# A change to a kernel

A Trainium2 kernel in Tile for eight cores. Each change is traced through the code before it is run; then its result is given, and at the end why.

## The inputs

From the reference program:

~~~python
D_MODEL = 1024
BATCH = 1
SEQ = 1024
DEPTH = 1
MIX_WIDTH = D_MODEL
RET_HEADS = 4
RET_DK = MIX_WIDTH // (2 * RET_HEADS)
RET_DV = MIX_WIDTH // (2 * RET_HEADS)
RET_WIDTH = RET_HEADS * RET_DV
RET_CHUNK = 128
DIFF_HEADS = 4
DIFF_DQK = MIX_WIDTH // (4 * DIFF_HEADS)
DIFF_DV = 2 * DIFF_DQK
DIFF_WIDTH = DIFF_HEADS * DIFF_DV
Q_BLOCK = 128
IN_SPLITS = [RET_HEADS * RET_DK, RET_HEADS * RET_DK, RET_WIDTH, RET_WIDTH,
             DIFF_HEADS * 2 * DIFF_DQK, DIFF_HEADS * 2 * DIFF_DQK, DIFF_WIDTH]
IN_COLS = sum(IN_SPLITS)
IN_OFFSETS = [int(o) for o in np.cumsum(IN_SPLITS)[:-1]]
PEER_HEADS = 8
PEER_TOPK = 16
N_KEYS = 128
N_EXPERTS = N_KEYS * N_KEYS
PEER_DQ = 256
PEER_TOKEN_BLOCK = 128
RMS_EPS = 1e-6
NEG_INF = -1e30
kernel_name = "hybrid_retnet_diffattn_peer"
_drawn_inputs = setup_float32
def setup_float32(seed: int = 0) -> dict:
    key = jax.random.key(0)
    ks = jax.random.split(key, 13)
    f = jnp.float32
    x = jax.random.normal(ks[0], (BATCH, SEQ, D_MODEL), f)
    norm_mix_g = 1.0 + 0.02 * jax.random.normal(ks[1], (DEPTH, D_MODEL), f)
    w_in = jax.random.normal(ks[2], (DEPTH, D_MODEL, IN_COLS), f) * D_MODEL ** -0.5
    diff_lambda = 0.1 * jax.random.normal(ks[3], (DEPTH, 4, DIFF_DQK), f)
    diff_subln_g = 1.0 + 0.02 * jax.random.normal(ks[4], (DEPTH, DIFF_DV), f)
    w_out = jax.random.normal(ks[5], (DEPTH, MIX_WIDTH, D_MODEL), f) * MIX_WIDTH ** -0.5
    norm_ffn_g = 1.0 + 0.02 * jax.random.normal(ks[6], (DEPTH, D_MODEL), f)
    peer_wq = jax.random.normal(ks[7], (DEPTH, D_MODEL, PEER_HEADS * PEER_DQ), f) * D_MODEL ** -0.5
    peer_subkeys = jax.random.normal(ks[8], (DEPTH, PEER_HEADS, 2, N_KEYS, PEER_DQ // 2), f) * (PEER_DQ // 2) ** -0.5
    peer_u = jax.random.normal(ks[9], (DEPTH, N_EXPERTS, D_MODEL), f) * D_MODEL ** -0.5
    peer_v = jax.random.normal(ks[10], (DEPTH, N_EXPERTS, D_MODEL), f) * PEER_TOPK ** -0.5
    final_norm_g = 1.0 + 0.02 * jax.random.normal(ks[11], (D_MODEL,), f)
    return {"x": x, "norm_mix_g": norm_mix_g, "w_in": w_in, "diff_lambda": diff_lambda,
            "diff_subln_g": diff_subln_g, "w_out": w_out, "norm_ffn_g": norm_ffn_g,
            "peer_wq": peer_wq, "peer_subkeys": peer_subkeys, "peer_u": peer_u,
            "peer_v": peer_v, "final_norm_g": final_norm_g}
def setup_float32(seed=0):
    import zlib
    import numpy as np
    out = dict(_drawn_inputs(seed))
    spreads = {}
    factors = {'diff_lambda': 7.069, 'diff_subln_g': 4.006, 'norm_ffn_g': 9.808, 'final_norm_g': 8.041}
    for name, (base, spread) in spreads.items():
        noise = np.random.default_rng([zlib.crc32(name.encode()), seed]).standard_normal(out[name].shape)
        drawn = base * np.exp(spread * noise) if base else spread * noise
        out[name] = __import__('jax').numpy.asarray(drawn.astype(out[name].dtype))
    for name, factor in factors.items():
        out[name] = (out[name] * factor).astype(out[name].dtype)
    return out
def setup_inputs():
    return {k: jnp.asarray(v).astype(jnp.bfloat16) for k, v in setup_float32(0).items()}
~~~

## The kernel

This version passes the check below. Parts that the changes do not touch are left out, as marked.

~~~python
from contextlib import ExitStack
import numpy as np
import ml_dtypes
# ... lines 4 to 9 stand in the diff
U16 = mybir.dt.uint16
OP = mybir.AluOpType
AF = mybir.ActivationFunctionType
AX = mybir.AxisListType
GROUPS = [list(range(8))]
SEG = [16 // (a + 1) for a in range(16)]
START = np.cumsum([0] + SEG)[:16]
NCAND = sum(SEG)
BIGNEG = -3.0e38
def input_shard_spec():
    return {}
# ... lines 21 to 41 stand in the diff
    iota16 = np.broadcast_to(np.arange(16)[:, None], (16, 16))
# ... lines 43 to 49 stand in the diff
        idf=np.eye(128).astype(np.float16),
        idb=np.eye(128).astype(ml_dtypes.bfloat16),
        iotax=np.broadcast_to(np.arange(128)[None, :, None], (128, 128, 16)).astype(np.float16),
        dec=np.broadcast_to(dec[None], (128, dec.size)).astype(np.float16),
    )
def kernel(tc, ins, outs):
    nc = tc.nc
    tab = {k: nc.inline_tensor(np.ascontiguousarray(v), name="tab_" + k) for k, v in _tables().items()}
    x, w_in, w_out, wq = ins["x"], ins["w_in"], ins["w_out"], ins["peer_wq"]
    out = outs[0]
    ET = mybir.EngineType
    spid = nc.sync.snap(nc.sync.partition_id())
    spar = nc.sync.snap(spid % 2)
    apid = nc.scalar.snap(nc.scalar.partition_id())
    ahead = nc.scalar.snap(apid // 2)
    V, S, G, T = nc.vector, nc.scalar, nc.gpsimd, nc.tensor
    K = 1024
    def xchg(dst, src, stream, rearrange=None, repeat=None):
        with tc.collective(replica_groups=GROUPS, shared_outs=[dst], sems=1, stream=stream) as cc:
            (recv,) = cc.sems
            inc = cc.remote_dma_broadcast_einops(dst, src, remote_sem=recv, rearrange=rearrange, repeat=repeat)
            cc.wait_inc(recv, inc, acquire=[dst])
    with ExitStack() as es:
        cst = es.enter_context(tc.sbuf_pool(name="cst", bufs=1))
        big = es.enter_context(tc.sbuf_pool(name="big", bufs=1))
        sm = es.enter_context(tc.sbuf_pool(name="sm", bufs=3))
        psA = es.enter_context(tc.psum_pool(name="psA", bufs=2))
        psB = es.enter_context(tc.psum_pool(name="psB", bufs=4))
        def bt(shape, dt, off, name):
            return big.tile(shape, dt, offset=int(off), name=name)
        def pa(shape, dt, name):
            return psA.tile(shape, dt, name=name, tag="a")
        def pb(shape, dt, name):
            return psB.tile(shape, dt, name=name, tag="b")
        idf = cst.tile([128, 128], F16, name="idf")
# ... lines 85 to 133 stand in the diff
        nc.sync.dma_start(out=gsub[:], in_=ins["diff_subln_g"][0:1, :].to_broadcast([128, 128]))
        nc.sync.dma_start(out=gffn[:], in_=ins["norm_ffn_g"][0].rearrange("(k p) -> p k", p=128), allow_slow_non_contiguous=True)
        gmf = cst.tile([128, 8], F32, name="gmf")
# ... lines 137 to 290 stand in the diff
            for kt in range(8):
                T.transpose(pt[:, kt, :], un[e1][:, kt * 128:(kt + 1) * 128], idb[:])
            if e1 % 2:
                S.activation(out=uT[e1][:], in_=pt[:], func=AF.Copy)
# ... lines 295 to 311 stand in the diff
        dl4 = dl[:].rearrange("p (a b) d -> p a b d", b=2)
        V.tensor_tensor(out=lp[:], in0=dl4[:, :, 0, :], in1=dl4[:, :, 1, :], op=OP.mult)
        V.tensor_reduce(out=lsum[:], in_=lp[:], axis=AX.X, op=OP.add)
        S.activation(out=lex[:], in_=lsum[:], func=AF.Exp)
        V.scalar_tensor_tensor(out=nlam[:], in0=lex[:, 1:2], scalar=-0.2, in1=lex[:, 0:1], op0=OP.add, op1=OP.subtract)
# ... lines 317 to 344 stand in the diff
            nc.sync.dma_start(out=wqs[:, kt, :], in_=wq[0, kt * 128:(kt + 1) * 128, :])
        vt = [bt([128, 1024], BF, 2 * K * e, f"v{e}") for e in range(16)]
        def load_v(e1):
# ... lines 348 to 355 stand in the diff
        def skpose():
            for q in range(2):
                pt = pb([128, 8, 128], BF, "pu")
                for kt in range(8):
# ... lines 360 to 376 stand in the diff
            rx = sm.tile([128, 1], F32, name="rx")
            jx = bt([128, 1024], F16, 150 * K, "jx")
            S.activation(out=jx[:], in_=x2[:], func=AF.Square, accum_out=sx[:])
            V.tensor_scalar(out=rx[:], in0=sx[:], scalar1=1.0 / 1024, scalar2=1e-6, op0=OP.mult, op1=OP.add)
            pow_rstd(rx[:], 128)
            xs2 = bt([128, 1024], F16, 148 * K, "xs2")
            xnT = cst.tile([128, 8, 128], F16, name="xnT")
            pt = [pb([128, 4, 128], F16, "pxn") for _ in range(2)]
            for q in range(2):
                V.tensor_scalar(out=xs2[:, q * 512:(q + 1) * 512], in0=x2[:, q * 512:(q + 1) * 512], scalar1=rx[:], scalar2=None, op0=OP.mult)
                for kt in range(4):
                    T.transpose(pt[q][:, kt, :], xs2[:, (4 * q + kt) * 128:(4 * q + kt + 1) * 128], idf[:])
            for q in range(2):
                V.tensor_tensor(out=xnT[:, 4 * q:4 * q + 4, :], in0=pt[q][:], in1=gff[:, 4 * q:4 * q + 4].unsqueeze(2).to_broadcast([128, 4, 128]), op=OP.mult)
            x2h = bt([128, 1024], F16, 176 * K, "x2h")
            S.activation(out=x2h[:], in_=x2[:], func=AF.Copy)
            xall = bt([128, 8, 8, 128], F16, 96 * K, "xall")
            xchg(xall[:], xnT[:], "x", repeat="R p k t -> S p R k t")
            qT = bt([128, 16, 128], F16, 160 * K, "qT")
            Sc = bt([128, 16, 128], F32, 152 * K, "Sc")
            def q_mm(g):
                ps = pb([128, 4, 128], F32, "pq")
                for j in range(4):
                    hs = g * 4 + j
                    for kt in range(8):
                        T.matmul(ps[:, j, :], wqs[:, kt, hs * 128:(hs + 1) * 128], xnT[:, kt, :], start=kt == 0, stop=kt == 7)
                V.tensor_copy(out=qT[:, g * 4:g * 4 + 4, :], in_=ps[:])
            def s_mm(g):
                ps2 = pb([128, 4, 128], F32, "pq")
                for j in range(4):
                    hs = g * 4 + j
                    T.matmul(ps2[:, j, :], qT[:, hs, :], skT[:, hs, :], start=True, stop=True)
                S.activation(out=Sc[:, g * 4:g * 4 + 4, :], in_=ps2[:], func=AF.Copy)
            q_mm(0)
            for g in range(1, 4):
                q_mm(g)
                s_mm(g - 1)
            dec = bt([128, 736], F16, 183 * K - 384, "dec")
            nc.sync.dma_start(out=dec[:], in_=tab["dec"][:, :])
            iotax = bt([128, 128, 16], F16, 183 * K + 1536 - 384, "iotax")
            nc.sync.dma_start(out=iotax[:], in_=tab["iotax"][:, :, :])
            vals = bt([128, 16, 16], F32, 180 * K, "vals")
            idxs = cst.tile([128, 16, 16], U16, name="idxs")
            cand = bt([128, 8, NCAND], F32, 181 * K, "cand")
            ctop = cst.tile([128, 8, 16], F32, name="ctop")
            cpos = cst.tile([128, 8, 16], U16, name="cpos")
            W3 = cst.tile([128, 3, 8, 16], F16, name="W3")
            WT = cst.tile([128, 3, 128], F16, name="WT")
            def topk():
                for hs in range(16):
                    S2 = sm.tile([128, 128], F32, name="S2", bufs=2)
                    V.max(out=vals[:, hs, 0:8], in_=Sc[:, hs, :])
                    V.match_replace(out=S2[:], in_to_replace=vals[:, hs, 0:8], in_values=Sc[:, hs, :], imm_value=BIGNEG)
                    V.max(out=vals[:, hs, 8:16], in_=S2[:])
                    V.max_index(out=idxs[:, hs, 0:8], in_max=vals[:, hs, 0:8], in_values=Sc[:, hs, :])
                    V.max_index(out=idxs[:, hs, 8:16], in_max=vals[:, hs, 8:16], in_values=S2[:])
                idf16 = sm.tile([128, 16, 16], F16, name="idf16", bufs=1)
# ... lines 434 to 436 left out
                for (a0, a1) in ((0, 1), (1, 2), (2, 3), (3, 4), (4, 5), (5, 8), (8, 16)):
                    n, na = SEG[a0], a1 - a0
                    o = int(START[a0])
                    V.tensor_tensor(
                        out=cand[:, :, o:o + n * na].rearrange("p h (a n) -> p h a n", a=na),
                        in0=vh[:, :, 0, a0:a1].unsqueeze(3).to_broadcast([128, 8, na, n]),
                        in1=vh[:, :, 1, 0:n].unsqueeze(2).to_broadcast([128, 8, na, n]),
                        op=OP.add)
                for h in range(8):
                    c2 = sm.tile([128, NCAND], F32, name="c2", bufs=2)
# ... lines 447 to 451 left out
                ce = sm.tile([128, 8, 16], F32, name="ce", bufs=1)
                V.tensor_tensor(out=ce[:], in0=ctop[:], in1=ctop[:, :, 0:1].to_broadcast([128, 8, 16]), op=OP.subtract)
                S.activation(out=ce[:], in_=ce[:], func=AF.Exp)
                csum = sm.tile([128, 8], F32, name="csum", bufs=1)
                V.tensor_reduce(out=csum[:], in_=ce[:], axis=AX.X, op=OP.add)
                crec = sm.tile([128, 8], F32, name="crec", bufs=1)
                V.reciprocal(out=crec[:], in_=csum[:])
                V.tensor_tensor(out=W3[:, 0, :, :], in0=ce[:], in1=crec[:].unsqueeze(2).to_broadcast([128, 8, 16]), op=OP.mult)
                pf = sm.tile([128, 8, 16], F16, name="pf", bufs=1)
                V.tensor_copy(out=pf[:], in_=cpos[:])
                d1 = sm.tile([128, 8, 15], F16, name="d1", bufs=1)
# ... lines 463 to 468 left out
                bsum = sm.tile([128, 8, 16], F16, name="bsum", bufs=1)
                isum = sm.tile([128, 8, 16], F16, name="isum", bufs=1)
                def b4(ap, n):
                    return ap.unsqueeze(1).to_broadcast([128, 8, n, 16])
                with nc.allow_low_precision("small exact integers"):
                    V.tensor_tensor(out=ge[:, :, 0:15, :], in0=pf[:].unsqueeze(2).to_broadcast([128, 8, 15, 16]), in1=b4(startx, 15), op=OP.is_ge)
                    V.tensor_tensor(out=tmp[:, :, 0:15, :], in0=ge[:, :, 0:15, :], in1=b4(dstartx, 15), op=OP.mult)
                    V.tensor_reduce(out=bsum[:], in_=tmp[:, :, 0:15, :].rearrange("p h a k -> p h k a"), axis=AX.X, op=OP.add)
                    V.tensor_tensor(out=bsum[:], in0=pf[:], in1=bsum[:], op=OP.subtract)
                    V.tensor_tensor(out=tmp[:, :, 0:15, :], in0=ge[:, :, 0:15, :], in1=d1[:].unsqueeze(3).to_broadcast([128, 8, 15, 16]), op=OP.mult)
                    V.tensor_reduce(out=isum[:], in_=tmp[:, :, 0:15, :].rearrange("p h a k -> p h k a"), axis=AX.X, op=OP.add)
                    V.tensor_tensor(out=W3[:, 1, :, :], in0=isum[:], in1=ih[:, :, 0, 0:1].to_broadcast([128, 8, 16]), op=OP.add)
                    V.tensor_tensor(out=ge[:], in0=bsum[:].unsqueeze(2).to_broadcast([128, 8, 16, 16]), in1=b4(iota16, 16), op=OP.is_equal)
                    V.tensor_tensor(out=tmp[:], in0=ge[:], in1=ih[:, :, 1, :].unsqueeze(3).to_broadcast([128, 8, 16, 16]), op=OP.mult)
                    V.tensor_reduce(out=W3[:, 2, :, :], in_=tmp[:].rearrange("p h a k -> p h k a"), axis=AX.X, op=OP.add)
            def wpose():
                ptw = pb([128, 3, 128], F16, "ptw")
                for q in range(3):
                    T.transpose(ptw[:, q, :], W3[:, q, :, :].rearrange("p h k -> p (h k)"), idf[:])
                V.tensor_copy(out=WT[:], in_=ptw[:])
            act = bt([128, 8, 16, 128], F16, 112 * K, "act")
            def u_mm(e1):
                for hf in range(2):
                    ps = pb([128, 512], F32, "pact")
                    for kt in range(8):
                        T.matmul(ps[:], uT[e1][:, kt, :], xall[:, :, kt, hf * 64:(hf + 1) * 64], start=kt == 0, stop=kt == 7)
                    S.activation(
                        out=act[:, 4 * hf:4 * hf + 4, e1, :].rearrange("p i (r t) -> p i r t", t=16),
                        in_=ps[:].rearrange("p (r i t) -> p i r t", r=8, i=4), func=AF.Gelu)
                if e1 + 4 < 16:
                    load_v(e1 + 4)
            gdst = [bt([128, 8, 16, 16], F16, (40 + 4 * i) * K, f"gdst{i}") for i in range(8)]
            orecv = [bt([128, 1024], F16, (144 + 2 * i) * K, f"orecv{i}") for i in range(8)]
            frecv = [bt([128, 1024], BF, (160 + 2 * i) * K, f"frecv{i}") for i in range(8)]
# ... lines 503 to 505 left out
            def g_mm(i):
                tsl = slice(16 * i, 16 * i + 16)
                def bc(q):
                    return WT[:, q, tsl].unsqueeze(1).to_broadcast([128, 128, 16])
                A, B = oh[0][i % 2], oh[1][i % 2]
                V.tensor_tensor(out=A[:], in0=iotax[:], in1=bc(1), op=OP.is_equal)
                V.tensor_tensor(out=A[:], in0=A[:], in1=bc(0), op=OP.mult)
# ... lines 513 to 515 left out
                for tq in range(4):
                    pg = pb([128, 4, 128], F32, "pg")
                    for tt in range(4):
                        T.matmul(pg[:, tt, :], B[:, :, tq * 4 + tt], A[:, :, tq * 4 + tt], start=True, stop=True)
                    S.activation(out=gsv[:, :, tq * 4:tq * 4 + 4], in_=pg[:].rearrange("p t e -> p e t"), func=AF.Copy)
                cc = cc_[0]
                inc = cc.remote_dma_broadcast_einops(gdst[i][:], gs[i][:], remote_sem=cc.sems[i], rearrange="R p S e t -> S p R e t")
                cc.wait_inc(cc.sems[i], inc, acquire=[gdst[i][:]])
            def v_mm(i):
                for eh in range(2):
                    av = act[:, i, eh * 8:eh * 8 + 8, :].rearrange("p e (r t) -> p e r t", t=16)
                    V.tensor_tensor(out=av, in0=av, in1=gdst[i][:, :, eh * 8:eh * 8 + 8, :].rearrange("p r e t -> p e r t"), op=OP.mult)
                po = pa([128, 1024], F32, "pv")
                for e1 in range(16):
                    for hf in range(2):
                        T.matmul(po[:, hf * 512:(hf + 1) * 512], act[:, i, e1, :], vt[e1][:, hf * 512:(hf + 1) * 512], start=e1 == 0, stop=e1 == 15)
                os_ = bt([128, 1024], F16, (96 + 2 * (i % 2)) * K, f"os{i}")
                S.activation(out=os_[:, 0:512], in_=po[:, 0:512], func=AF.Copy)
                V.tensor_copy(out=os_[:, 512:1024], in_=po[:, 512:1024])
                cc = cc_[0]
                inc = cc.remote_dma_broadcast_einops(orecv[i][:], os_[:], remote_sem=cc.sems[8 + i], rearrange="R (S a) c -> S (R a) c")
                cc.wait_inc(cc.sems[8 + i], inc, acquire=[orecv[i][:]])
            def r_mm(i):
                pf_ = pa([128, 1024], F32, "pfin")
                for hf in range(2):
                    c = slice(hf * 512, hf * 512 + 512)
                    T.matmul(pf_[:, c], selt[:], orecv[i][:, c], start=True, stop=True)
                P0 = 32 * (i // 2)
                rows = slice(P0, P0 + 32)
                ft = bt([128, 1024], F32, 100 * K, f"ft{i}")
                V.tensor_tensor(out=ft[rows, :], in0=pf_[rows, :], in1=x2h[rows, :], op=OP.add)
                sf = sm.tile([128, 1], F32, name="sf", bufs=2)
                jf = bt([128, 1024], F16, 104 * K, f"jf{i}")
                S.activation(out=jf[rows, :], in_=ft[rows, :], func=AF.Square, accum_out=sf[rows, :])
                rf = sm.tile([128, 1], F32, name="rf", bufs=2)
                V.tensor_scalar(out=rf[rows, :], in0=sf[rows, :], scalar1=1.0 / 1024, scalar2=1e-6, op0=OP.mult, op1=OP.add)
                G.tensor_tensor(out=rf[rows, :], in0=rf[rows, :], in1=negh[rows, 0:1], op=OP.pow)
                fs = bt([128, 1024], BF, (106 + 2 * (i % 2)) * K, f"fs{i}")
                V.scalar_tensor_tensor(out=fs[rows, :], in0=ft[rows, :], scalar=rf[rows, :], in1=gfin[rows, :], op0=OP.mult, op1=OP.mult)
                cc = cc_[0]
                inc = cc.remote_dma_broadcast_einops(frecv[i][:], fs[16 * i:16 * i + 16, :], remote_sem=cc.sems[16 + i], repeat="R a c -> S (R a) c")
                cc.wait_inc(cc.sems[16 + i], inc, acquire=[frecv[i][:]])
# ... lines 558 to 561 left out
            for e1 in range(1, 11):
                u_mm(e1)
# ... lines 564 to 566 left out
            with tc.collective(replica_groups=GROUPS, shared_outs=outs_, sems=24, stream="m") as cc:
                cc_[0] = cc
                for e1 in range(12, 16):
# ... lines 570 to 578 left out
~~~

## The check

Each version is built for the chip and then run in the instruction-level simulator with its race detector on. The run must end, and the outputs must be finite and agree with the reference within bounds. A version can fail by a data race, a semaphore race, a deadlock, NaN or inf, wrong values, a read of memory that it has not written, or a refusal by the build. The simulator fills memory that was never written with NaN and refuses most reads of bytes that still belong to an earlier tile. Tile gives a tile its slot at its first write; tiles of one tag take their slots in the order in which the code first writes them, while other ready work may be reordered; a deadlock over slots is found when the kernel is built.

## Change 1, to the kernel above

~~~diff
--- before.py
+++ after.py
@@ -4,6 +4,7 @@
 import concourse.bass as bass
 import concourse.tile as tile
 from concourse import mybir
+from concourse.replica_groups import get_hbm_peer
 F32 = mybir.dt.float32
 F16 = mybir.dt.float16
 BF = mybir.dt.bfloat16
@@ -21,21 +22,23 @@
 def _tables():
     r = np.arange(128)
     m = np.arange(128)
-    dmask = np.zeros((8, 128, 8, 128), np.float64)
-    causal = np.zeros((8, 128, 256), np.float32)
-    kpos = np.zeros((8, 1, 1024), np.float64)
+    dmask = np.zeros((8, 128, 2, 4, 128), np.float64)
+    causal = np.zeros((8, 128, 2, 128), np.float32)
+    causT = np.zeros((8, 128, 2, 128), np.float32)
+    kpos = np.zeros((8, 2, 1, 512), np.float64)
     for c in range(8):
         h, p = c // 2, c % 2
         lg = np.log1p(-(2.0 ** (-5.0 - h)))
+        slope = 2.0 ** (-8.0 * (h + 1) / 4)
         koff = [128 * (r // 64) + 64 * (p if u == 0 else 1 - p) + r % 64 for u in range(2)]
         qoff = 128 * (m // 64) + 64 * p + m % 64
-        for d in range(8):
-            dist = 256 * (d // 2) + qoff[None, :] - koff[d % 2][:, None]
-            dmask[c, :, (3 - d // 2) * 2 + d % 2, :] = np.where(dist >= 0, np.exp(lg * np.maximum(dist, 0)), 0.0) * 128.0 ** -0.5
-        k2 = np.concatenate(koff)
-        causal[c] = np.where(qoff[:, None] >= k2[None, :], 0.0, -1e30)
-        slope = 2.0 ** (-8.0 * (h + 1) / 4)
-        kpos[c, 0] = slope * (256 * np.arange(4)[:, None] + k2[None, :]).reshape(-1)
+        for u in range(2):
+            for d in range(4):
+                dist = 256 * d + qoff[None, :] - koff[u][:, None]
+                dmask[c, :, u, 3 - d, :] = np.where(dist >= 0, np.exp(lg * np.maximum(dist, 0)), 0.0) * 128.0 ** -0.5
+            causal[c, :, u, :] = np.where(qoff[:, None] >= koff[u][None, :], 0.0, -1e30)
+            causT[c, :, u, :] = causal[c, :, u, :].T
+            kpos[c, u, 0] = slope * (256 * np.arange(4)[:, None] + koff[u][None, :]).reshape(-1)
     sel = (np.arange(128)[:, None] % 16 == np.arange(128)[None, :] % 16)
     startx = np.broadcast_to(START[1:, None], (15, 16))
     dstartx = np.broadcast_to(np.diff(START)[:, None], (15, 16))
@@ -43,7 +46,7 @@
     dec = np.concatenate([startx.reshape(-1), dstartx.reshape(-1), iota16.reshape(-1)])
     return dict(
         dmask=dmask.astype(np.float16),
-        causal=causal.astype(ml_dtypes.bfloat16),
+        causal=np.stack([causal, causT], 2).astype(ml_dtypes.bfloat16),
         kpos=kpos.astype(np.float16),
         sel=sel.astype(np.float16),
         ones=np.ones((128, 128), np.float16),
@@ -85,49 +88,57 @@
         idb = cst.tile([128, 128], BF, name="idb")
         gmix = cst.tile([128, 8], BF, name="gmix")
         gffn = cst.tile([128, 8], BF, name="gffn")
-        xt = [bt([128, 2, 1024], BF, (96 + 4 * q) * K, f"x{q}") for q in range(4)]
+        xt = [bt([128, 2, 1024], BF, (96 + 4 * q) * K, f"x{q}") for q in range(2)]
         xv = x[0].rearrange("(i e two r) d -> e two r i d", e=2, two=2, r=64)
         def load_x(hf):
-            for u in range(2):
-                hh = spar if u == 0 else 1 - spar
-                for e in range(2):
-                    nc.sync.dma_start(
-                        out=xt[2 * hf + u][64 * e:64 * e + 64, :, :],
-                        in_=xv[e, bass.ds(hh, 1), :, 2 * hf:2 * hf + 2, :].rearrange("o r i d -> (o r) i d"))
-        win = [bt([128, 8, 128], BF, (112 + 2 * s) * K, f"win{s}") for s in range(7)]
+            for e in range(2):
+                nc.sync.dma_start(
+                    out=xt[hf][64 * e:64 * e + 64, :, :],
+                    in_=xv[e, bass.ds(spar, 1), :, 2 * hf:2 * hf + 2, :].rearrange("o r i d -> (o r) i d"))
+        win = {s: bt([128, 8, 128], BF, (112 + 2 * z) * K, f"win{s}") for z, s in enumerate((1, 5, 0, 4))}
+        wvg = bt([128, 8, 3, 128], BF, 120 * K, "wvg")
         wv = w_in[0].rearrange("(k p) (s h c) -> s p k h c", p=128, s=7, h=4)
-        def load_w(s):
-            nc.scalar.dma_start(out=win[s][:], in_=wv[s, :, :, bass.ds(ahead, 1), :].rearrange("p k o c -> p k (o c)"))
+        def load_w(s, dst):
+            nc.scalar.dma_start(out=dst, in_=wv[s, :, :, bass.ds(ahead, 1), :].rearrange("p k o c -> p k (o c)"))
         nc.sync.dma_start(out=idb[:], in_=tab["idb"][:, :])
         load_x(0)
+        load_x(1)
         nc.scalar.dma_start(out=gmix[:], in_=ins["norm_mix_g"][0].rearrange("(k p) -> p k", p=128), allow_slow_non_contiguous=True)
         for s in (1, 5, 0, 4):
-            load_w(s)
+            load_w(s, win[s][:])
+        for z, s in enumerate((2, 6, 3)):
+            load_w(s, wvg[:, :, z, :])
         nc.sync.dma_start(out=idf[:], in_=tab["idf"][:, :])
-        load_x(1)
-        for s in (2, 6, 3):
-            load_w(s)
         ones = cst.tile([128, 128], F16, name="ones")
         nc.sync.dma_start(out=ones[:], in_=tab["ones"][:, :])
-        kA = bt([128, 1024], F16, 129 * K, "kA")
-        kB = bt([128, 1024], F16, 131 * K, "kB")
+        kA = [bt([128, 512], F16, (129 + 2 * u) * K, f"kA{u}") for u in range(2)]
+        kB = [bt([128, 512], F16, (130 + 2 * u) * K, f"kB{u}") for u in range(2)]
         qA = bt([128, 512], F16, 133 * K, "qA")
         qB = bt([128, 512], F16, 134 * K, "qB")
-        G.memset(kA[64:128, :], 0.0)
-        G.memset(kB[0:64, :], 0.0)
-        G.memset(qA[64:128, :], 0.0)
-        G.memset(qB[0:64, :], 0.0)
+        for t in kA + [qA]:
+            G.memset(t[64:128, :], 0.0)
+        for t in kB + [qB]:
+            G.memset(t[0:64, :], 0.0)
         G.memset(qA[64:65, :], 1.0)
         G.memset(qB[0:1, :], 1.0)
+        for u in range(2):
+            G.memset(kA[u][96:97, :], 1.0)
+            G.memset(kB[u][32:33, :], 1.0)
         negh = cst.tile([128, 8], F32, name="negh")
         G.memset(negh[:], -0.5)
-        kpsrc = tab["kpos"][bass.ds(spid, 1), :, :].rearrange("o p j -> (o p) j")
-        nc.sync.dma_start(out=kA[64:65, :], in_=kpsrc)
-        nc.sync.dma_start(out=kB[0:1, :], in_=kpsrc)
-        dmask = bt([128, 8, 128], F16, 126 * K, "dmask")
-        nc.sync.dma_start(out=dmask[:], in_=tab["dmask"][bass.ds(spid, 1), :, :, :].rearrange("o p d m -> (o p) d m"))
-        causal = bt([128, 256], BF, 128 * K, "causal")
-        nc.sync.dma_start(out=causal[:], in_=tab["causal"][bass.ds(spid, 1), :, :].rearrange("o p j -> (o p) j"))
+        vv = [bt([128, 4, 2, 130], F16, 138 * K + 2304 * u, f"vv{u}") for u in range(2)]
+        G.memset(vv[0][:, :, :, 128:130], 1.0)
+        nmw = [cst.tile([128, 128], F16, name=f"nmw{z}") for z in range(2)]
+        for z in range(2):
+            G.memset(nmw[z][:], 0.0)
+        for u in range(2):
+            kpsrc = tab["kpos"][bass.ds(spid, 1), u, :, :].rearrange("o p j -> (o p) j")
+            nc.sync.dma_start(out=kA[u][64:65, :], in_=kpsrc)
+            nc.sync.dma_start(out=kB[u][0:1, :], in_=kpsrc)
+        causal = bt([128, 2, 2, 128], BF, 128 * K, "causal")
+        nc.sync.dma_start(out=causal[:], in_=tab["causal"][bass.ds(spid, 1), :, :, :, :].rearrange("o p z u j -> (o p) z u j"))
+        dmask = bt([128, 2, 4, 128], F16, 126 * K, "dmask")
+        nc.sync.dma_start(out=dmask[:], in_=tab["dmask"][bass.ds(spid, 1), :, :, :, :].rearrange("o p u d m -> (o p) u d m"))
         dl = cst.tile([128, 4, 64], BF, name="dl")
         nc.sync.dma_start(out=dl[:], in_=ins["diff_lambda"][0:1, :, :].to_broadcast([128, 4, 64]))
         gsub = cst.tile([128, 128], BF, name="gsub")
@@ -137,154 +148,140 @@
         V.tensor_copy(out=gmf[:], in_=gmix[:])
         def pow_rstd(dst, n):
             G.tensor_tensor(out=dst, in0=dst, in1=negh[0:n, 0:dst.shape[1]], op=OP.pow)
-        ss8 = cst.tile([128, 8], F32, name="ss8")
-        rs8 = cst.tile([128, 8], F32, name="rs8")
-        rs8h = cst.tile([128, 8], F32, name="rs8h")
-        xT = bt([128, 8, 2, 512], F16, 136 * K, "xT")
-        rB = bt([128, 1024], F32, 165 * K, "rB")
-        xT_tiles = {}
+        ss4 = cst.tile([128, 4], F32, name="ss4")
+        rs4 = cst.tile([128, 4], F32, name="rs4")
+        rs4h = cst.tile([128, 4], F32, name="rs4h")
+        xT = bt([128, 8, 512], F16, 145 * K, "xT")
+        rB = bt([128, 512], F32, 165 * K, "rB")
         def xpose(hf):
-            ps = [pa([128, 4, 512], BF, f"pt{hf}{z}") for z in range(2)]
+            ps = [pa([128, 4, 2, 128], BF, f"pt{hf}{z}") for z in range(2)]
+            for j in range(2):
+                for kt in range(8):
+                    T.transpose(ps[kt // 4][:, kt % 4, j, :], xt[hf][:, j, kt * 128:(kt + 1) * 128], idb[:])
+            for kt in range(8):
+                dst = xT[:, kt, hf * 256:(hf + 1) * 256].rearrange("p (j m) -> p j m", j=2)
+                if kt % 2 == 0:
+                    V.tensor_scalar(out=dst, in0=ps[kt // 4][:, kt % 4, :, :], scalar1=gmf[:, kt:kt + 1], scalar2=None, op0=OP.mult)
+                else:
+                    S.activation(out=dst, in_=ps[kt // 4][:, kt % 4, :, :], func=AF.Copy, scale=gmf[:, kt:kt + 1])
+        def norms():
             for j in range(4):
-                i_, u = j // 2, j % 2
-                src = xt[2 * hf + u][:, i_, :]
-                for kt in range(8):
-                    T.transpose(ps[kt // 4][:, kt % 4, j * 128:(j + 1) * 128], src[:, kt * 128:(kt + 1) * 128], idb[:])
-            for kt in range(8):
-                if kt % 2 == 0:
-                    V.tensor_scalar(out=xT[:, kt, hf, :], in0=ps[kt // 4][:, kt % 4, :], scalar1=gmf[:, kt:kt + 1], scalar2=None, op0=OP.mult)
-                else:
-                    S.activation(out=xT[:, kt, hf, :], in_=ps[kt // 4][:, kt % 4, :], func=AF.Copy, scale=gmf[:, kt:kt + 1])
-        def norms(hf):
-            for j in range(4):
-                i_, u = j // 2, j % 2
-                b = 4 * hf + j
-                junk = bt([128, 1024], BF, (171 + 0 * j) * K, f"junk{b}")
-                S.activation(out=junk[:], in_=xt[2 * hf + u][:, i_, :], func=AF.Square, accum_out=ss8[:, b:b + 1])
-            sl = slice(4 * hf, 4 * hf + 4)
-            V.tensor_scalar(out=rs8[:, sl], in0=ss8[:, sl], scalar1=1.0 / 1024, scalar2=1e-6, op0=OP.mult, op1=OP.add)
-            pow_rstd(rs8[:, sl], 128)
-            V.tensor_scalar(out=rs8h[:, sl], in0=rs8[:, sl], scalar1=0.5, scalar2=None, op0=OP.mult)
+                junk = bt([128, 1024], BF, 167 * K, f"junk{j}")
+                S.activation(out=junk[:], in_=xt[j // 2][:, j % 2, :], func=AF.Square, accum_out=ss4[:, j:j + 1])
+            V.tensor_scalar(out=rs4[:], in0=ss4[:], scalar1=1.0 / 1024, scalar2=1e-6, op0=OP.mult, op1=OP.add)
+            pow_rstd(rs4[:], 128)
+            V.tensor_scalar(out=rs4h[:], in0=rs4[:], scalar1=0.5, scalar2=None, op0=OP.mult)
             pr = pb([128, 4, 128], F32, "prB")
             for j in range(4):
                 dg = sm.tile([128, 128], F16, name="dg", bufs=2)
-                V.tensor_scalar(out=dg[:], in0=idf[:], scalar1=rs8[:, 4 * hf + j:4 * hf + j + 1], scalar2=None, op0=OP.mult)
+                V.tensor_scalar(out=dg[:], in0=idf[:], scalar1=rs4[:, j:j + 1], scalar2=None, op0=OP.mult)
                 T.matmul(pr[:, j, :], ones[:], dg[:], start=True, stop=True)
-            S.activation(out=rB[:, hf * 512:(hf + 1) * 512], in_=pr[:].rearrange("p j m -> p (j m)"), func=AF.Copy)
-        kr = bt([128, 1024], F16, 152 * K, "kr")
-        qr = bt([128, 512], F16, 154 * K, "qr")
-        vv = bt([128, 8, 2, 128], F16, 155 * K, "vv")
-        sil = bt([128, 4, 128], F32, 159 * K, "sil")
-        def proj_k(hf, kind):
+            S.activation(out=rB[:], in_=pr[:].rearrange("p j m -> p (j m)"), func=AF.Copy)
+        kr = [bt([128, 512], F16, (135 + u) * K, f"kr{u}") for u in range(2)]
+        qr = bt([128, 512], F16, 137 * K, "qr")
+        sil = bt([128, 4, 128], F32, 143 * K, "sil")
+        def proj(s):
             ps = pb([128, 512], F32, "pp")
             for kt in range(8):
-                T.matmul(ps[:], win[1 + 4 * kind][:, kt, :], xT[:, kt, hf, :], start=kt == 0, stop=kt == 7)
-            c = slice(hf * 512, hf * 512 + 512)
-            if kind == 0:
-                V.tensor_tensor(out=kr[:, c], in0=ps[:], in1=rB[:, c], op=OP.mult)
+                T.matmul(ps[:], win[s][:, kt, :], xT[:, kt, :], start=kt == 0, stop=kt == 7)
+            if s == 1:
+                V.tensor_tensor(out=kr[0][:], in0=ps[:], in1=rB[:], op=OP.mult)
+            elif s == 0:
+                V.tensor_tensor(out=qr[:], in0=ps[:], in1=rB[:], op=OP.mult)
+            elif s == 5:
+                V.tensor_tensor(out=kA[0][0:64, :], in0=ps[0:64, :], in1=rB[0:64, :], op=OP.mult)
+                V.tensor_tensor(out=kB[0][64:128, :], in0=ps[64:128, :], in1=rB[64:128, :], op=OP.mult)
             else:
-                V.tensor_tensor(out=kA[0:64, c], in0=ps[0:64, :], in1=rB[0:64, c], op=OP.mult)
-                V.tensor_tensor(out=kB[64:128, c], in0=ps[64:128, :], in1=rB[64:128, c], op=OP.mult)
-        def own(ap):
-            return ap.rearrange("p (i u m) -> p i u m", i=2, u=2)[:, :, 0, :]
-        def proj_q(hf, kind):
-            ps = pb([128, 2, 128], F32, "pp")
+                V.scalar_tensor_tensor(out=qA[0:64, :], in0=ps[0:64, :], scalar=0.125, in1=rB[0:64, :], op0=OP.mult, op1=OP.mult)
+                V.scalar_tensor_tensor(out=qB[64:128, :], in0=ps[64:128, :], scalar=0.125, in1=rB[64:128, :], op0=OP.mult, op1=OP.mult)
+        def proj_vg(b):
+            ps = pb([128, 384], F32, "pp")
             for kt in range(8):
-                T.matmul(ps[:], win[4 * kind][:, kt, :], own(xT[:, kt, hf, :]), start=kt == 0, stop=kt == 7)
-            c = slice(hf * 256, hf * 256 + 256)
-            rb = own(rB[:, hf * 512:(hf + 1) * 512])
-            def t3(ap):
-                return ap.rearrange("p (i m) -> p i m", i=2)
-            if kind == 0:
-                V.tensor_tensor(out=t3(qr[:, c]), in0=ps[:], in1=rb, op=OP.mult)
-            else:
-                V.scalar_tensor_tensor(out=t3(qA[0:64, c]), in0=ps[0:64], scalar=0.125, in1=rb[0:64], op0=OP.mult, op1=OP.mult)
-                V.scalar_tensor_tensor(out=t3(qB[64:128, c]), in0=ps[64:128], scalar=0.125, in1=rb[64:128], op0=OP.mult, op1=OP.mult)
-        def proj_v(b):
-            ps = pb([128, 2, 128], F32, "pp")
-            for kind in range(2):
-                for kt in range(8):
-                    T.matmul(ps[:, kind, :], xT[:, kt, b // 4, (b % 4) * 128:(b % 4) * 128 + 128], win[2 + 4 * kind][:, kt, :], start=kt == 0, stop=kt == 7)
-            S.activation(out=vv[:, b, :, :], in_=ps[:], func=AF.Copy, scale=rs8[:, b:b + 1])
-        def proj_g(i):
-            ps = pb([128, 128], F32, "pp")
-            for kt in range(8):
-                T.matmul(ps[:], xT[:, kt, i // 2, (i % 2) * 256:(i % 2) * 256 + 128], win[3][:, kt, :], start=kt == 0, stop=kt == 7)
+                T.matmul(ps[:], xT[:, kt, b * 128:(b + 1) * 128], wvg[:, kt, :, :].rearrange("p s c -> p (s c)"), start=kt == 0, stop=kt == 7)
+            S.activation(out=vv[0][:, b, :, 0:128], in_=ps[:, 0:256].rearrange("p (s c) -> p s c", s=2), func=AF.Copy, scale=rs4[:, b:b + 1])
             th = sm.tile([128, 128], F32, name="th", bufs=2)
             rg = sm.tile([128, 128], F32, name="rg", bufs=2)
-            S.activation(out=th[:], in_=ps[:], func=AF.Tanh, scale=rs8h[:, 2 * i:2 * i + 1])
-            S.activation(out=rg[:], in_=ps[:], func=AF.Copy, scale=rs8[:, 2 * i:2 * i + 1])
-            V.scalar_tensor_tensor(out=sil[:, i, :], in0=th[:], scalar=1.0, in1=rg[:], op0=OP.add, op1=OP.mult)
+            S.activation(out=th[:], in_=ps[:, 256:384], func=AF.Tanh, scale=rs4h[:, b:b + 1])
+            V.tensor_scalar(out=rg[:], in0=ps[:, 256:384], scalar1=rs4[:, b:b + 1], scalar2=None, op0=OP.mult)
+            V.scalar_tensor_tensor(out=sil[:, b, :], in0=th[:], scalar=1.0, in1=rg[:], op0=OP.add, op1=OP.mult)
         ysend = bt([128, 8, 2, 64], F16, 161 * K, "ysend")
         yrecv = bt([128, 2, 8, 64], F16, 163 * K, "yrecv")
         nlam = cst.tile([128, 1], F32, name="nlam")
         gsf = cst.tile([128, 128], F32, name="gsf")
-        slot = {1: 0, 3: 1, 2: 0, 0: 1}
-        def attn(i):
-            nk = 2 * i + 2
-            ncol = nk * 128
-            z = slot[i]
-            pex = []
-            zs = sm.tile([128, 2], F32, name="zs")
-            for p, (q_, k_) in enumerate(((qA, kA), (qB, kB))):
-                ps = pa([128, 1024], F32, "psS")
-                qs = q_[:, i * 128:(i + 1) * 128]
-                for c0 in range(0, ncol - 256, 512):
-                    cn = min(512, ncol - 256 - c0)
-                    T.matmul(ps[:, c0:c0 + cn], qs, k_[:, c0:c0 + cn], start=True, stop=True)
-                T.matmul(ps[:, ncol - 256:ncol], qs, k_[:, ncol - 256:ncol], start=True, stop=False)
-                T.matmul(ps[:, ncol - 256:ncol], idb[:], causal[:], start=False, stop=True)
-                nm = sm.tile([128, 1], F32, name="nm")
-                V.tensor_reduce(out=nm[:], in_=ps[:, 0:ncol], axis=AX.X, op=OP.max, negate=True)
-                pe_ = bt([128, 1024], F16, (96 + 4 * z + 2 * p) * K, f"pex{p}{i}")
-                S.activation(out=pe_[:, 0:ncol], in_=ps[:, 0:ncol], func=AF.Exp, bias=nm[:], accum_out=zs[:, p:p + 1])
-                pex.append(pe_)
-            smk = bt([128, 8, 128], F16, (108 + 2 * z) * K, f"smk{i}")
-            for k0 in range(0, nk, 4):
-                kn = min(4, nk - k0)
+        PT, smk = {}, {}
+        halves = ((qA, kA, 96), (qB, kB, 32))
+        def blk(i):
+            return slice(i * 128, (i + 1) * 128)
+        def att_max(i):
+            n = i + 1
+            for q_, k_, row in halves:
+                ps = pa([128, 2, 512], F32, "psS")
+                for u in range(2):
+                    if i:
+                        T.matmul(ps[:, u, 0:i * 128], q_[:, blk(i)], k_[u][:, 0:i * 128], start=True, stop=True)
+                    T.matmul(ps[:, u, blk(i)], q_[:, blk(i)], k_[u][:, blk(i)], start=True, stop=False)
+                    T.matmul(ps[:, u, blk(i)], idb[:], causal[:, 0, u, :], start=False, stop=True)
+                with nc.allow_low_precision("row max rounded to fp16"):
+                    V.tensor_reduce(out=nmw[i % 2][:, row:row + 1], in_=ps[:, :, 0:n * 128], axis=AX.XY, op=OP.max, negate=True)
+        def att_exp(i):
+            n = i + 1
+            pn = pb([128, 128], F32, "pn")
+            T.matmul(pn[:], nmw[i % 2][:], idf[:], start=True, stop=True)
+            V.tensor_copy(out=qA[96:97, blk(i)], in_=pn[96:97, :])
+            S.activation(out=qB[32:33, blk(i)], in_=pn[32:33, :], func=AF.Copy)
+            for z, (q_, k_, row) in enumerate(halves):
+                ps = pa([128, 2, 4, 128], F32, "psT")
+                for u in range(2):
+                    for kb in range(n):
+                        T.matmul(ps[:, u, kb, :], k_[u][:, blk(kb)], q_[:, blk(i)], start=True, stop=kb != i)
+                        if kb == i:
+                            T.matmul(ps[:, u, kb, :], idb[:], causal[:, 1, u, :], start=False, stop=True)
+                PT[i, z] = bt([128, 2, 4, 128], F16, (96 + 4 * (i % 2) + 2 * z) * K, f"PT{i}{z}")
+                S.activation(out=PT[i, z][:, :, 0:n, :], in_=ps[:, :, 0:n, :], func=AF.Exp)
+        def att_ret(i):
+            n = i + 1
+            smk[i] = bt([128, 2, 4, 128], F16, (104 + 2 * (i % 2)) * K, f"smk{i}")
+            for u in range(2):
                 ps = pb([128, 4, 128], F32, "pr")
-                for kk in range(kn):
-                    T.matmul(ps[:, kk, :], kr[:, (k0 + kk) * 128:(k0 + kk + 1) * 128], qr[:, i * 128:(i + 1) * 128], start=True, stop=True)
-                d0 = (3 - i) * 2 + k0
-                V.tensor_tensor(out=smk[:, k0:k0 + kn, :], in0=ps[:, 0:kn, :], in1=dmask[:, d0:d0 + kn, :], op=OP.mult)
-            po = pb([128, 2, 128], F32, "po")
-            for kb in range(nk):
-                T.matmul(po[:, 0, :], smk[:, kb, :], vv[:, kb, 0, :], start=kb == 0, stop=kb == nk - 1)
-            rz = sm.tile([128, 2], F32, name="rz")
-            V.reciprocal(out=rz[:], in_=zs[:])
-            V.tensor_tensor(out=rz[:, 1:2], in0=rz[:, 1:2], in1=nlam[:], op=OP.mult)
-            V.tensor_scalar(out=pex[0][:, 0:ncol], in0=pex[0][:, 0:ncol], scalar1=rz[:, 0:1], scalar2=None, op0=OP.mult)
-            V.scalar_tensor_tensor(out=pex[0][:, 0:ncol], in0=pex[1][:, 0:ncol], scalar=rz[:, 1:2], in1=pex[0][:, 0:ncol], op0=OP.mult, op1=OP.add)
-            pt = pb([128, 8, 128], F16, "pat")
-            at = bt([128, 8, 128], F16, (104 + 2 * z) * K, f"at{i}")
-            for kb in range(nk):
-                T.transpose(pt[:, kb, :], pex[0][:, kb * 128:(kb + 1) * 128], idf[:])
-            S.activation(out=at[:, 0:nk, :], in_=pt[:, 0:nk, :], func=AF.Copy)
-            po2 = pb([128, 128], F32, "po2")
-            for kb in range(nk):
-                T.matmul(po2[:], at[:, kb, :], vv[:, kb, 1, :], start=kb == 0, stop=kb == nk - 1)
+                for kb in range(n):
+                    T.matmul(ps[:, kb, :], kr[u][:, blk(kb)], qr[:, blk(i)], start=True, stop=True)
+                V.tensor_tensor(out=smk[i][:, u, 0:n, :], in0=ps[:, 0:n, :], in1=dmask[:, u, 3 - i:4, :], op=OP.mult)
+        def att_out(i):
+            n = i + 1
+            po = pb([128, 3, 130], F32, "po")
+            kbs = [(u, kb) for u in range(2) for kb in range(n)]
+            for z in range(3):
+                w = 128 if z == 0 else 129
+                for t, (u, kb) in enumerate(kbs):
+                    lhs = smk[i] if z == 0 else PT[i, z - 1]
+                    T.matmul(po[:, z, 0:w], lhs[:, u, kb, :], vv[u][:, kb, min(z, 1), 0:w], start=t == 0, stop=t == len(kbs) - 1)
             ss = sm.tile([128, 2], F32, name="ssy")
             jk = sm.tile([128, 128], F16, name="jk", bufs=2)
-            S.activation(out=jk[:], in_=po[:, 0, :], func=AF.Square, accum_out=ss[:, 0:1])
+            S.activation(out=jk[:], in_=po[:, 0, 0:128], func=AF.Square, accum_out=ss[:, 0:1])
+            rz = sm.tile([128, 2], F32, name="rz")
+            V.reciprocal(out=rz[:].unsqueeze(2), in_=po[:, 1:3, 128:129])
+            V.tensor_tensor(out=rz[:, 1:2], in0=rz[:, 1:2], in1=nlam[:], op=OP.mult)
+            dy = sm.tile([128, 128], F32, name="dy", bufs=2)
+            V.tensor_scalar(out=dy[:], in0=po[:, 1, 0:128], scalar1=rz[:, 0:1], scalar2=None, op0=OP.mult)
+            V.scalar_tensor_tensor(out=dy[:], in0=po[:, 2, 0:128], scalar=rz[:, 1:2], in1=dy[:], op0=OP.mult, op1=OP.add)
             jk2 = sm.tile([128, 128], F16, name="jk2", bufs=2)
-            S.activation(out=jk2[:], in_=po2[:], func=AF.Square, accum_out=ss[:, 1:2])
+            S.activation(out=jk2[:], in_=dy[:], func=AF.Square, accum_out=ss[:, 1:2])
             rs = sm.tile([128, 2], F32, name="rsy")
             V.tensor_scalar(out=rs[:, 0:1], in0=ss[:, 0:1], scalar1=4.0 / 128, scalar2=4e-6, op0=OP.mult, op1=OP.add)
             V.tensor_scalar(out=rs[:, 1:2], in0=ss[:, 1:2], scalar1=1.0 / 128, scalar2=1e-6, op0=OP.mult, op1=OP.add)
             pow_rstd(rs[:], 128)
             yy = sm.tile([128, 2, 128], F16, name="yy", bufs=2)
-            V.scalar_tensor_tensor(out=yy[:, 0, :], in0=po[:, 0, :], scalar=rs[:, 0:1], in1=sil[:, i, :], op0=OP.mult, op1=OP.mult)
-            V.scalar_tensor_tensor(out=yy[:, 1, :], in0=po2[:], scalar=rs[:, 1:2], in1=gsf[:], op0=OP.mult, op1=OP.mult)
+            V.scalar_tensor_tensor(out=yy[:, 0, :], in0=po[:, 0, 0:128], scalar=rs[:, 0:1], in1=sil[:, i, :], op0=OP.mult, op1=OP.mult)
+            V.scalar_tensor_tensor(out=yy[:, 1, :], in0=dy[:], scalar=rs[:, 1:2], in1=gsf[:], op0=OP.mult, op1=OP.mult)
             pty = pb([128, 2, 128], F16, "pty")
             for k in range(2):
                 T.transpose(pty[:, k, :], yy[:, k, :], idf[:])
             V.tensor_copy(out=ysend[:, 2 * i:2 * i + 2, :, :], in_=pty[:].rearrange("p k (s m) -> p s k m", s=2))
-        ring = [None] * 20
         uT = [bt([128, 8, 128], BF, 2 * K * (e + 4), f"uT{e}") for e in range(16)]
         uview = ins["peer_u"][0]
         un = {}
         def load_u(e1):
-            un[e1] = bt([128, 1024], BF, (175 + 2 * (e1 % 4)) * K, f"un{e1}")
+            un[e1] = bt([128, 1024], BF, (171 + 2 * (e1 % 6)) * K, f"un{e1}")
             nc.sync.dma_start(out=un[e1][:], in_=uview[bass.ds(spid * 2048 + e1 * 128, 128), :])
         def upose(e1):
             pt = pb([128, 8, 128], BF, "pu")
@@ -295,17 +292,22 @@
             else:
                 V.tensor_copy(out=uT[e1][:], in_=pt[:])
         xpose(0)
-        norms(0)
-        proj_k(0, 0)
-        proj_k(0, 1)
-        proj_q(0, 0)
-        proj_q(0, 1)
         xpose(1)
-        norms(1)
+        norms()
+        proj(1)
+        proj(5)
         for b in range(4):
-            proj_v(b)
-        proj_g(0)
-        proj_g(1)
+            proj_vg(b)
+        proj(4)
+        proj(0)
+        remote = [(kr[1][:], kr[0][:]), (kA[1][0:64, :], kA[0][0:64, :]), (kB[1][64:128, :], kB[0][64:128, :]), (vv[1][:], vv[0][:])]
+        with tc.collective(replica_groups=GROUPS, shared_outs=[d for d, _ in remote], sems=4, stream="kv") as cc:
+            for arm in tc.SwitchCoreId([ET.Pool], n=128):
+                peer = get_hbm_peer(arm.pa)
+                for (d, s_), sem in zip(remote, cc.sems):
+                    cc.remote_dma(d, s_, remote_sem=sem, pid=peer.peer_pid, routing_id=peer.peer_routing_id, dma_engine_mask=peer.peer_dma_mask)
+            for (d, s_), sem in zip(remote, cc.sems):
+                cc.wait_inc(sem, 16, acquire=[d])
         lp = sm.tile([128, 2, 64], F32, name="lp", bufs=1)
         lsum = sm.tile([128, 2], F32, name="lsum")
         lex = sm.tile([128, 2], F32, name="lex")
@@ -317,28 +319,43 @@
         V.tensor_scalar(out=gsf[:], in0=gsub[:], scalar1=0.8, scalar2=None, op0=OP.mult)
         gff = cst.tile([128, 8], F32, name="gff")
         V.tensor_copy(out=gff[:], in_=gffn[:])
-        attn(1)
-        proj_k(1, 0)
-        proj_k(1, 1)
-        proj_q(1, 0)
-        proj_q(1, 1)
-        for b in range(4, 8):
-            proj_v(b)
-        proj_g(2)
-        proj_g(3)
-        attn(3)
-        attn(2)
-        attn(0)
-        for e1 in range(16):
+        for e1 in range(6):
             load_u(e1)
-            if e1 < 8:
-                upose(e1)
+        ups = iter(range(16))
+        def up():
+            e = next(ups)
+            if e >= 6:
+                load_u(e)
+            upose(e)
+        att_max(3)
+        att_ret(3)
+        att_max(2)
+        att_exp(3)
+        up()
+        att_ret(2)
+        att_max(1)
+        att_exp(2)
+        up()
+        att_out(3)
+        att_ret(1)
+        att_max(0)
+        att_exp(1)
+        up()
+        att_out(2)
+        att_ret(0)
+        att_exp(0)
+        up()
+        att_out(1)
+        up()
+        att_out(0)
+        for _ in range(3):
+            up()
         wo = bt([128, 8, 1024], BF, 72 * K, "wo")
         nc.sync.dma_start(out=wo[:], in_=w_out[0].rearrange("(k p) d -> p k d", p=128))
         skn = bt([128, 16, 128], BF, 88 * K, "skn")
         skT = bt([128, 16, 128], BF, 92 * K, "skT")
         nc.sync.dma_start(out=skn[:], in_=ins["peer_subkeys"][0].rearrange("h s k d -> k (h s) d"))
-        xown = bt([128, 1024], BF, 171 * K, "xown")
+        xown = bt([128, 1024], BF, 110 * K, "xown")
         nc.sync.dma_start(out=xown[:], in_=x[0, bass.ds(spid * 128, 128), :])
         wqs = bt([128, 8, 2048], BF, 40 * K, "wqs")
         for kt in range(8):
@@ -348,8 +365,6 @@
             nc.sync.dma_start(out=vt[e1][:], in_=ins["peer_v"][0][bass.ds(spid * 2048 + e1 * 128, 128), :])
         for e1 in range(4):
             load_v(e1)
-        gfin = bt([128, 1024], BF, 178 * K, "gfin")
-        nc.sync.dma_start(out=gfin[:], in_=ins["final_norm_g"][:].rearrange("(o d) -> o d", o=1).to_broadcast([128, 1024]))
         selt = cst.tile([128, 128], F16, name="selt")
         nc.sync.dma_start(out=selt[:], in_=tab["sel"][:, :])
         xchg(yrecv[:], ysend[:], "y", rearrange="R p S k m -> S p k R m")
@@ -360,17 +375,19 @@
                     T.transpose(pt[:, kt, :], skn[:, q * 8 + kt, :], idb[:])
                 V.tensor_copy(out=skT[:, q * 8:q * 8 + 8, :], in_=pt[:])
         with tc.manual_schedule(engines={ET.PE}):
-            for e1 in range(8, 12):
-                upose(e1)
+            for _ in range(4):
+                up()
             px = pa([128, 1024], F32, "px")
             for kind in range(2):
                 for h in range(4):
                     kb = kind * 4 + h
                     for hf in range(2):
                         T.matmul(px[:, hf * 512:(hf + 1) * 512], yrecv[:, kind, 2 * h:2 * h + 2, :].rearrange("p r m -> p (r m)"), wo[:, kb, hf * 512:(hf + 1) * 512], start=kb == 0, stop=kb == 7)
-            for e1 in range(12, 16):
-                upose(e1)
+            for _ in range(4):
+                up()
             skpose()
+            gfin = bt([128, 1024], BF, 178 * K, "gfin")
+            nc.sync.dma_start(out=gfin[:], in_=ins["final_norm_g"][:].rearrange("(o d) -> o d", o=1).to_broadcast([128, 1024]))
             x2 = bt([128, 1024], F32, 144 * K, "x2")
             V.tensor_tensor(out=x2[:], in0=px[:], in1=xown[:], op=OP.add)
             sx = sm.tile([128, 1], F32, name="sx")
~~~

### Trace

1. The diff, in order.
 - The import adds `get_hbm_peer`.
 - `_tables` reshapes dmask to (8,128,2,4,128), kpos to (8,2,1,512) and causal to a stack with its transpose.
 - Loads: `xt` shrinks to two own-row tiles at 96K and 100K. The four `win` tiles sit at 112K–120K and `wvg` at 120K–126K.
 - `kA`, `kB`, `kr` and `vv` become pairs, with u=1 filled by a remote DMA. Rows 96 and 32 are new, `nmw` is new, and `xT` and `rB` are halved.
 - Attention splits into `att_max`, `att_exp`, `att_ret` and `att_out`. Tags are "a" (two slots of two banks) and "b" (four banks).
 - A "kv" collective appears with four semaphores.
 - `un` rotates over six slots, `up()` interleaves with attention, `xown` moves to 110K and `gfin` moves later.

2. Tables. `np.stack([causal, causT], 2)` gives (8,128,z,u,128), matching the `o p z u j` load. `dmask[..., u, 3 - d, :]` read at `3 - i:4` gives kb the distance d = i−kb. For i=3, kb 0..3 gives d 3..0; for i=0 only index 3, d=0. The peer's own rows have offset 64(1−p), which is `koff[1]` here. Since 2h and 2h+1 share a head, the exchanged keys belong to the right head. Consistent.

3. Fixed addresses. `kA` is at 129K and 131K, `kB` at 130K and 132K, `qA` 133K, `qB` 134K, `kr` 135K and 136K, `qr` 137K. One `vv` tile takes 4·2·130·2 = 2080 bytes, so the second ends at 138K+4384, below `sil` at 143K. `xT` covers 145K–153K, `ysend` and `yrecv` 161K–165K, `rB` 165K–167K, `junk` 167K–169K, `un` 171K–183K. `causal` is 1 KiB at 128K. No live pair overlaps.

4. Pools, in bytes. The last printed big tile, `iotax`, ends at 192640. The Trainium skill's SBUF page leaves 224−16 KiB, about 208 KiB, so about 20,200 remain. Printed cst tiles come to about 7968 with the 512 of `nmw`. Printed sm tiles come to about 10528 with the 1024 of `dy`. The sum is 18496, leaving about 1.7 KiB. Some declarations (lines 434–436, 463–468, 503–505) are left out; `ge` and `tmp`, at 4 KiB each, could not have fitted in sm even before. Growth is about 1.3 KiB, and printed lines show no overflow.

5. Who writes the augmented rows? `kA[u][64:128]` is zeroed, row 96 becomes 1 and row 64 gets kpos. The `qA` half is zeroed and row 64 set to 1. So during `att_max(i)` row 96 of `qA` is 0 and adds nothing. `att_exp(i)` then writes `qA[96:97, blk(i)]` from `pn[96:97, :]`. As lhsT, `nmw` gives pn[m,n] = nmw[n,m], so row 96 holds column 96, the negated max. Partitions match, likewise row 32 for `qB`. All 128 columns of `nmw` were zeroed, so the matmul reads no unwritten bytes.

6. Is an `nmw` buffer overwritten early? The order is max3, max2, exp3, max1, exp2, max0, exp1, exp0. Buffer 1 serves i=3, then i=1 after exp3. Buffer 0 serves i=2, then i=0 after exp2. Each read precedes the next write.

7. fp16 max. Head 0's kpos reaches about 256, so rounding is around 0.125. The rounded shift multiplies numerator and the ones-column denominator alike, and exp stays near 1. Masked entries add −1e30 and give 0. No inf.

8. PSUM. `psS` and `psT` are 4 KiB each, one bank per u; `po` is 3·130·4 = 1560 bytes, in one bank. Do its three groups clobber one another? The PSUM page says `first_mm` clears bits, not data, and groups z=0,1,2 run one after another, so finished sums stay. The same closes kb = i in `psT`: start, then the causal matmul finishes before another start. `psT` is read only as `0:n`, and column 128 is read only for z=1,2, where w=129 wrote it.

9. Attention tile reuse. PT[1] takes PT[3]'s bytes at `att_exp(1)`, after `att_out(3)`; PT[0] takes PT[2]'s after `att_out(2)`. `smk[1]` and `smk[0]` follow the same outs. PT[3] at 100K replaces `xt[1]`, whose transposes and norms are earlier. No slot awaits a later reader.

10. `vv` contents. `G.memset(vv[0][:, :, :, 128:130], 1.0)` and four `proj_vg` passes fill everything; `vv[1]` has no local write but the whole tile is sent, ones included. `kr[1]` arrives whole; `kA[1][0:64]` and `kB[1][64:128]` arrive remotely while their other halves are filled locally, on different partitions.

11. Can the kv waits be met by the wrong increment? Four transfers use four semaphores, one each, and `cc.wait_inc(sem, 16, acquire=[d])` waits for the full count, as the DMA page requires for landed data. `shared_outs` lists all four destinations, so the peer's readiness goes through the collective like the other exchanges. Each arm's `zip` pairs the same semaphores. The sixteen-count rests on the peer engine mask, `peer.peer_dma_mask`; for SWDGE the DMA page states that all 16 engines post, but says nothing of a mask.

12. `up()` and `un`. Calls number 5 + 3 before the manual block and 4 + 4 inside: 16, exhausting the iterator exactly. Trip e=6 loads into e=0's bytes after `upose(0)`; e=11 takes 181K after e=5; e=15 takes 177K after e=9. `gfin` at 178K–180K overlaps residues 3 and 4; its DMA now follows all sixteen, so no load waits on a long-lived `gfin`.

13. Other moves. `xown` at 110K–112K overlaps no live tile; `xall` later covers it after `x2` has read it. The reduce over XY lies within `allow_low_precision`. The reciprocal has shapes [128,2,1] on both sides, reading fp32 PSUM. GpSimd touches only SBUF here. Rows start at 32, 64 or 96.

14. Weighing. Nothing in the printed lines gives an unordered access, unread slot or wrong index. The riskiest new access is the read of `k_[1]` and `vv[1]` after the peer write; it is closed by `cc.wait_inc(sem, 16, acquire=[d])` on a separate semaphore per transfer. Residual doubt lies in the masked peer DMA and pool space. The version is forecast to pass.

Verdict before the run: it passes the check (chance of passing: 73 in 100).

### Result

The version passed the check.

## Why change 1 passed

A near version deadlocked:

~~~text
concourse.bass_interp.DeadlockException: Deadlock detected!
Tile xall_1570 (needed by I-1572, InstRemoteDMABroadcastHostgenTriggerAnt from kernel.py::71) is waiting for a slot of tag 'offset=98304 bytes=16384 bufs=1 align_bytes=32' of pool 'big' (bufs=1); live tiles on the bytes of that tag's free slots: xown_1369.
Tile un9_1423 (needed by I-1424, InstDMACopy from kernel.py::285) is waiting for a slot of tag 'offset=181248 bytes=2048 bufs=1 align_bytes=32' of pool 'big' (bufs=1); live tiles on the bytes of that tag's free slots: gfin_1400.
If tiles on the same bytes must be live at the same time, give one of them other bytes, for example with offset= or a larger ring window.
[cut]
~~~

From that version to this one:

~~~diff
--- before.py
+++ after.py
@@ -366,6 +366,4 @@
         for e1 in range(4):
             load_v(e1)
-        gfin = bt([128, 1024], BF, 178 * K, "gfin")
-        nc.sync.dma_start(out=gfin[:], in_=ins["final_norm_g"][:].rearrange("(o d) -> o d", o=1).to_broadcast([128, 1024]))
         selt = cst.tile([128, 128], F16, name="selt")
         nc.sync.dma_start(out=selt[:], in_=tab["sel"][:, :])
@@ -389,4 +387,6 @@
                 up()
             skpose()
+            gfin = bt([128, 1024], BF, 178 * K, "gfin")
+            nc.sync.dma_start(out=gfin[:], in_=ins["final_norm_g"][:].rearrange("(o d) -> o d", o=1).to_broadcast([128, 1024]))
             x2 = bt([128, 1024], F32, 144 * K, "x2")
             V.tensor_tensor(out=x2[:], in0=px[:], in1=xown[:], op=OP.add)
~~~

The easiest break was the placement of `gfin`. It takes 178K–180K, while `un` rotates as `(171 + 2 * (e1 % 6)) * K`, so residue 3 (177K–179K) and residue 4 (179K–181K) share its bytes. Eight `up()` calls run before the manual block. The loads of `un9`, `un10` and `un15` therefore come inside it.

The near version wrote `gfin` ahead of that block. The message shows `un9` waiting at 181248 (177K) with `gfin` live, and `xall` waiting at 98304 (96K) with `xown` live. The code likely closes the cycle as follows:
- `gfin` is last read in `r_mm`, which depends on the `xall` exchange.
- `xall` needs the bytes of `xown`, which is released by the `x2` add, and that add reads `px`.
- Under `tc.manual_schedule(engines={ET.PE})`, `upose(9)` precedes the `px` matmuls, and it needs `un9`.

Here the `gfin` DMA stands after the last `up()` and `skpose()`, so the code writes every `un` tile first. The rule, from the message and the stated Tile behaviour, is that a tile takes its bytes at its first write and keeps them until its last use. The kernel before the change also wrote `gfin` early, but its loop called `load_u` for all sixteen tiles before that.

The trace in hindsight. The forecast was right. Step 12 decided it: it names the shared residues 3 and 4 and the DMA that follows all sixteen loads, though it does not trace the cycle through `px`, `xown` and `xall`. Step 11 is false where it says `cc.wait_inc(sem, 16, acquire=[d])` "waits for the full count". The call only declares the count and holds no engine; this core's later reads and writes of `d` wait. Step 14 repeats that closure and ranks the peer data as riskiest, while the near version's fault lay at `gfin`. Step 13's list of start rows leaves out 0, where `qB[0:1, :]` and `kA[0][0:64, :]` begin. The recounted totals hold: 7968, 10528 and 18496, with about 1,700 bytes left. Step 4 rested on left-out declarations and step 11 on the masked peer send; the pass settles both for the checker. The chip was not run.

To carry over. When a rotating set of fixed-offset tiles is widened and its loads move later, check each long-lived tile sharing those bytes: its first write must follow the last such load whenever its last reader depends on that load, through manual engine order included.
